# A change to a kernel

A Trainium2 kernel in raw Bass. Each change is traced through the code before it is run; then its result is given, and at the end why.

## The inputs

From the reference program:

~~~python
D_MODEL = 1024
BATCH = 1
SEQ = 512
DEPTH = 1
DEC_BATCH = 8
DEC_SEQ = 1
PAST_LEN = 2048
PAGE_SIZE = 128
H_A = 4
DK_A = 128
DV_A = 128
W_QK_A = H_A * DK_A
W_V_A = H_A * DV_A
C_CONV = 2 * W_QK_A + W_V_A
CONV_W = 4
CHUNK = 64
H_B = 8
HD_B = 64
W_B = H_B * HD_B
MOBA_BLOCK = 256
MOBA_TOPK = 3
Q_BLOCK = 64
ROPE_THETA = 500000.0
ROT_DIM = HD_B // 4
D_FF = 4 * D_MODEL
EPS = 1e-6
SPLIT_SIZES = (C_CONV, W_V_A, H_A, H_A, W_B, W_B, W_B, D_MODEL, D_MODEL)
N_IN = C_CONV + W_V_A + 2 * H_A + 3 * W_B + 2 * D_MODEL
F32 = jnp.float32
kernel_name = 'hybrid_gated_delta_moba_step'
_drawn_inputs = setup_inputs
def setup_inputs(seed: int = 0) -> dict:
    key = jax.random.key(seed)
    keys = jax.random.split(key, 20)
    n_pages = PAST_LEN // PAGE_SIZE
    n_pool = (DEC_BATCH * n_pages * 5) // 4
    def normal(k, shape, scale):
        return jax.random.normal(k, shape, F32) * scale
    def gain(k, shape):
        return 1.0 + normal(k, shape, 0.02)
    perm = jax.random.permutation(keys[4], n_pool)
    page_table = perm[:DEC_BATCH * n_pages].reshape(DEC_BATCH, n_pages).astype(jnp.int32)
    dt = jnp.exp(jax.random.uniform(keys[9], (DEPTH, H_A), F32, math.log(1e-3), math.log(1e-1)))
    return {
        'x_prompt': normal(keys[0], (BATCH, SEQ, D_MODEL), 1.0),
        'x_sample': normal(keys[1], (DEC_BATCH, DEC_SEQ, D_MODEL), 1.0),
        'cache_k': normal(keys[2], (DEPTH, n_pool, PAGE_SIZE, H_B, HD_B), 1.0),
        'cache_v': normal(keys[3], (DEPTH, n_pool, PAGE_SIZE, H_B, HD_B), 1.0),
        'page_table': page_table,
        'state_delta': normal(keys[5], (DEPTH, DEC_BATCH, H_A, DK_A, DV_A), 0.05),
        'state_conv': normal(keys[6], (DEPTH, DEC_BATCH, CONV_W - 1, C_CONV), 1.0),
        'norm1_w': gain(keys[7], (DEPTH, D_MODEL)),
        'w_in': normal(keys[8], (DEPTH, D_MODEL, N_IN), D_MODEL ** -0.5),
        'conv_w': normal(keys[10], (DEPTH, CONV_W, C_CONV), CONV_W ** -0.5),
        'a_log': jnp.log(jax.random.uniform(keys[11], (DEPTH, H_A), F32, 1.0, 16.0)),
        'dt_bias': dt + jnp.log(-jnp.expm1(-dt)),
        'delta_norm_w': gain(keys[12], (DEPTH, DV_A)),
        'w_proj_a': normal(keys[13], (DEPTH, W_V_A, D_MODEL), W_V_A ** -0.5),
        'w_proj_b': normal(keys[14], (DEPTH, W_B, D_MODEL), W_B ** -0.5),
        'w_out': normal(keys[15], (DEPTH, D_MODEL, D_MODEL), D_MODEL ** -0.5),
        'norm2_w': gain(keys[16], (DEPTH, D_MODEL)),
        'w_up': normal(keys[17], (DEPTH, D_MODEL, D_FF), D_MODEL ** -0.5),
        'w_down': normal(keys[18], (DEPTH, D_FF, D_MODEL), D_FF ** -0.5),
        'norm_f_w': gain(keys[19], (D_MODEL,)),
    }
def setup_inputs(seed=0):
    import zlib
    import numpy as np
    out = dict(_drawn_inputs(seed))
    spreads = {}
    factors = {'delta_norm_w': 65.478,
     'norm2_w': 9.353,
     'norm_f_w': 23.397,
     'cache_k': 4.447,
     'cache_v': 4.073}
    for name, (base, spread) in spreads.items():
        noise = np.random.default_rng([zlib.crc32(name.encode()), seed]).standard_normal(out[name].shape)
        drawn = base * np.exp(spread * noise) if base else spread * noise
        out[name] = jnp.asarray(drawn.astype(out[name].dtype))
    for name, factor in factors.items():
        out[name] = (out[name] * factor).astype(out[name].dtype)
    return out
~~~

## The kernel

This version passes the check below. Parts that the changes do not touch are left out, as marked.

~~~python
from contextlib import ExitStack
import numpy as np
import concourse.bass as bass
from concourse import mybir
ALU = mybir.AluOpType
ACT = mybir.ActivationFunctionType
AX = mybir.AxisListType
F32 = mybir.dt.float32
F32R = mybir.dt.float32r
I32 = mybir.dt.int32
U8 = mybir.dt.uint8
P = 128
DM = 1024
SEQ = 512
NS = 8
NT = SEQ + NS
KT = DM // P
# ... lines 18 to 20 left out
HA, DA = 4, 128
# ... lines 22 to 32 left out
CHUNK = 128
NCH = SEQ // CHUNK
# ... lines 35 to 59 left out
def delta_order():
    slots = [[(stage, c) for c in range(p, NCH, 2) for stage in STAGES] for p in range(2)]
    n = len(slots[0])
    order = []
    for i in range(n + LAG):
        if i < n:
            order.append(slots[0][i])
        if i >= LAG:
            order.append(slots[1][i - LAG])
    return order
GROUPS = NS * NPAGE // 2
ROUNDS = GROUPS // 2
U_C, U_Z, U_TURN = 13, 25, 7
# ... lines 73 to 94 stand in the diff
        fill[5 + half].append(("sm_kv", half))
        fill[6 + half].append(("sm_rows", half))
    for k in range(3):
# ... lines 98 to 104 stand in the diff
            if r == 15:
                fill[at + 2].append(("turn_values", 0))
    return fill
# ... lines 108 to 138 left out
def hybrid_step(nc, const_f, const_m, x_prompt, x_sample, cache_k, cache_v, page_table, state_delta, state_conv,
# ... lines 140 to 147 left out
    with ExitStack() as ctx:
        pos = [16512]
        def at(name, shape, dt=F32, offset=None):
# ... lines 151 to 176 left out
        ss = at("ss", [P, 8])
# ... lines 178 to 180 left out
        nbeta = at("nbeta", [P, 5, HA])
        gg = at("gg", [P, 5, HA])
        gt = at("gt", [P, 5, HA])
        gc = at("gc", [P, NCH, HA])
        egc = at("egc", [P, NCH, HA])
        glx = at("glx", [P, NCH, 2 * HA])
        ckb = at("ckb", [P, NCH, HA])
# ... lines 188 to 214 left out
        eps = at("eps", [P, 1])
# ... lines 216 to 259 left out
        An = at("An", [P, 2, HA, P], F32, d0 + 12288)
# ... lines 261 to 277 left out
        ps = ctx.enter_context(nc.psum_tensor("ps", [P, 8 * 512], F32))
        def bank(b, n=512, rows=P):
# ... lines 280 to 294 left out
        a_own, v_own, g_own = sem("a_own"), sem("v_own"), sem("g_own")
        w_split_hi, w_split_lo, unit_done = sem("w_split_hi"), sem("w_split_lo"), sem("unit_done")
        unit_out = sem("unit_out")
# ... lines 298 to 304 stand in the diff
            mh_out ml_out h_out sq2_out ssum_ready hx_h hx_l rel_out relsq_out uu_ready uh_out ul_out yt_turned
            hw_out yf_sums yf_root yf_inv ys_out ys_done y_act y_dve v_scaled vb_masked vb_turned att_norm att_turned""".split()
        S = {n: sem(n) for n in names}
        once = {
            "vector": """fw_out scr_out masks_out rope_q ba_out sp_in gate_ready gc_out own_out z_out0 z_out1
                z_out2 sm_ms ssr_in z_out3 sm_kq sm_bc sm_dlt sm_oms sel_red bias_ready lg_biased row_sums den_out
                sm_on sm_onl os_ready os_l inv_ready""".split(),
            "scalar": """sig_out sp_out egc_out sm_eg sm_tanh sm_sq ssr_out sm_rows0 sm_rows1 sm_osq tail_out0 tail_out1 tail_out2
                lg_exp own_exp sm_oroot sm_oh os_h""".split(),
# ... lines 314 to 324 left out
        def done(name):
            engine, i = once_at[name]
            return once_sem[engine], i + 1
# ... lines 328 to 348 left out
        def split_high(act, u, base=0):
# ... lines 350 to 353 left out
            act.activation(w_high[:, u % 2], w_raw[:, s], ACT.Copy).then_inc(S_hi, 1)
        def split_low(dve, u, base=0):
            dve.wait_ge(S_hi, base + (u + 1))
            dve.tensor_tensor(w_low[:, u % 2], w_raw[:, u % 4], w_high[:, u % 2].bitcast(F32),
                              ALU.subtract).then_inc(S_lo, 1)
# ... lines 359 to 391 left out
        def _(sp):
# ... lines 393 to 454 left out
            for g in range(groups, GROUPS):
                key_group(g)
                if g == groups + 1:
                    sp.wait_ge(S["pt_turned"], NA)
                    sp.wait_ge(S["att_pv"], NA)
                    sp.wait_ge(S["att_turned"], 4)
# ... lines 461 to 518 left out
        def _(g):
# ... lines 520 to 547 left out
            def new_row_taps():
                g.wait_ge(unit_out, U_C + NC12)
# ... lines 550 to 552 left out
                for i in range(CW - 1):
# ... lines 554 to 557 left out
                    else:
                        ins.then_inc(S["bd_out"], 1)
            def new_row_silu():
                g.wait_ge(*done("sm_tanh"))
                link(g.tensor_tensor(xp4[:, :, :, 0], xp4[:, :, :, 0], cvs[:], ALU.mult))
                g.tensor_tensor(cvs[:], cvs[:], xp4[:, :, :, 0], ALU.add).then_inc(S["bd_out"], 1)
            def new_row_factors():
                g.wait_ge(*done("sm_eg"))
                g.wait_ge(*done("gate_ready"))
                eye3 = bc(cf[0:NS, K_ID:K_ID + NS].rearrange("r (b o) -> r b o", o=1), [NS, NS, HA])
                g.tensor_tensor(bd64[:, 0:32].rearrange("r (b h) -> r b h", b=NS),
                                bc(eg8[:].rearrange("r (o h) -> r o h", o=1), [NS, NS, HA]), eye3, ALU.mult)\
# ... lines 570 to 575 stand in the diff
                if c >= 2:
                    g.wait_ge(S["o_sums"], c - 1)
                g.tensor_tensor(qkt[:, p], An[:, p], bc(cf[:, K_TRI:K_TRI + P].rearrange("p (o t) -> p o t", o=1), [P, HA, P]),
                                ALU.mult).then_inc(S["dec_t"], 1)
# ... lines 580 to 586 stand in the diff
                    behind[taken + keys_in_step(n)] = U_C + 2 + n // 2
                taken += keys_in_step(n)
# ... lines 589 to 600 stand in the diff
                    if b * 8 + r == 41:
# ... lines 602 to 607 stand in the diff
                        g.wait_ge(S_lo, behind[b * 8 + r])
                    g.wait_ge(kv_landed[r % 4], b * 64 + 32 * (r // 4 + 1))
# ... lines 610 to 615 left out
            for stage, c in delta_order():
                if stage == "decays" and c >= 2:
                    upper_decays(c)
                if stage == "turn":
# ... lines 620 to 624 left out
                    g.wait_ge(S["q_turned"], c + 1)
                    g.wait_ge(S["qg_scaled"], c + 1)
                    g.wait_ge(S["k_scaled"], c + 1)
# ... lines 628 to 633 stand in the diff
                        g.wait_ge(S["q_scaled"], c + 2)
                        g.tensor_tensor(q, q, wide(qks[:, c + 2, 0:HA]), ALU.mult).then_inc(S["q_scaled"], 1)
                        g.wait_ge(S["k_scaled"], c + 2)
                        g.tensor_tensor(k, k, wide(qks[:, c + 2, HA:]), ALU.mult).then_inc(S["k_scaled"], 1)
# ... lines 638 to 652 left out
        def _(act):
# ... lines 654 to 661 left out
            A(s1[:, 0:1], eps[:], ACT.Sqrt)
            for i, t in enumerate(TILES):
                n = P if t < 4 else NS
                act.wait_ge(x_landed[t], 16)
                A(junk[0:n, :], xin[0:n, t, :], ACT.Square, scale=DM ** -0.5, accum_out=ss[0:n, t:t + 1])\
                    .then_inc(S["x_squares"], 1)
                act.wait_ge(S["x_squares"], i + 1)
                A(rstd[0:n, t:t + 1], ss[0:n, t:t + 1], ACT.Sqrt, bias=eps[0:n]).then_inc(S["x_roots"], 1)
            act.wait_ge(S["xn_ready"], 1)
            A(xh[:, :, SEQ:NT], xn[:, 0, 0:KT * NS].rearrange("p (k b) -> p k b", k=KT), ACT.Copy)\
# ... lines 672 to 680 left out
            def kept_raw(i):
# ... lines 682 to 684 left out
                A(ht[:, 4 * part:4 * part + 4, t * P:t * P + n],
                  bank(7).rearrange("p (k c) -> p k c", k=4)[:, :, 0:n], ACT.Copy).then_inc(S["ht_out"], 1)
            def turned_out(m):
# ... lines 688 to 692 left out
                A(dst, src, ACT.Copy).then_inc(S["mt_out"], 1)
                A(mts[:, m * P:(m + 1) * P], bank(6, P, NS), ACT.Copy).then_inc(S["mts_out"], 1)
# ... lines 695 to 704 left out
            for u, (kind, j, _) in enumerate(UNITS1[:U_C]):
# ... lines 706 to 716 left out
                if kind in "qkv":
# ... lines 718 to 720 left out
                    A(mq[:, m % 2], mix_ps(u), ACT.Copy).then_inc(unit_out, 1)
                    if kind == "v":
                        act.wait_ge(unit_out, u + 1)
                        A(vnew_s[:, j], mq[:, m % 2, SEQ:NT], ACT.Copy).then_inc(S["vn_out"], 1)
                        act.wait_ge(S["vn_out"], j + 1)
                else:
                    A(baf[:], unit_ps(u % 2)[0:8, :], ACT.Copy).then_inc(unit_out, 1)
# ... lines 728 to 730 left out
                if u == 7:
                    act.wait_ge(*done("ba_out"))
                    A(beta[:], ba[:, :, 0:HA], ACT.Tanh, scale=0.5).then_inc(*did("sig_out"))
# ... lines 734 to 736 left out
                    A(gt[:], gt[:], ACT.Ln, bias=1.0).then_inc(*did("sp_out"))
                if U_TURN <= u:
                    head_out(u - U_TURN + u // 12)
                if u == 12:
                    split_high(act, 14)
                    act.wait_ge(*done("gc_out"))
                    A(egc[:], gc[:], ACT.Exp).then_inc(*did("egc_out"))
            def conv_taps(m):
                act.wait_ge(unit_done, U_C + m + 1)
# ... lines 746 to 749 left out
                A(tail[:, m], woven_ps(m)[:, SEQ - 3:NT], ACT.Copy).then_inc(unit_out, 1)
            def conv_tanh(m):
                act.wait_ge(S["conv_out"], m + 1)
                act.wait_ge(unit_out, U_C + m + 1)
                A(woven_ps(m)[:, 0:SEQ], cvr[:, m % 2], ACT.Tanh).then_inc(S["th_out"], 1)
            def z_tanh(m):
                act.wait_ge(unit_done, U_C + m + 1)
                A(zs[:, m - NC12], woven_ps(m), ACT.Tanh, scale=0.5).then_inc(unit_out, 1)
            def turned_probs(n):
# ... lines 759 to 762 left out
                A(probt[:, n % 2, 0:M], bank(6, M), ACT.Copy).then_inc(S["pt_out"], 1)
# ... lines 764 to 772 left out
            def attention_high(c):
                act.wait_ge(S["att_turned"], c + 1)
                if c == 0:
                    act.wait_ge(stored_kv, 64)
                A(onb_h[:, :, c * P:(c + 1) * P], turn_bank.rearrange("p (t c) -> p t c", t=4),
                  ACT.Copy).then_inc(S["onb_h_out"], 1)
# ... lines 779 to 781 left out
            for n in range(NA):
# ... lines 783 to 794 left out
                if n % 2:
                    if 1 <= m <= NC12:
                        conv_turned_out(m - 1)
                    split_high(act, U_C + m + 2)
# ... lines 799 to 804 left out
                if n == 24:
                    A(eg8[:], gg[0:NS, 4, :], ACT.Exp).then_inc(*did("sm_eg"))
                if n == 26:
                    act.wait_ge(S["bd_out"], 1)
                    A(xp4[:, :, :, 0], cvs[:], ACT.Tanh).then_inc(*did("sm_tanh"))
                if n == 28:
                    act.wait_ge(S["bd_out"], 2)
# ... lines 812 to 825 left out
                        .then_inc(stored_kv, 16)
                if h == TURN_AT and q_t >= 1:
                    attention_high(q_t - 1)
# ... lines 829 to 839 stand in the diff
                    load_unit(act, u + 4)
                act.wait_ge(unit_done, u + 1)
                if n == 3:
                    act.wait_ge(*done("sm_kv1"))
# ... lines 844 to 849 stand in the diff
            for i, (stage, c) in enumerate(delta_order()):
                p, rep = c % 2, c // 2
                lv = int(stage[-1]) if stage[-1].isdigit() else 0
                n_lv = (LEVELS - 1) * rep + lv
                X, Y = (by_head(b) for b in slot_banks(p))
                if stage == "decays":
# ... lines 856 to 869 stand in the diff
                    act.wait_ge(S["ktr_turned"], c + 1)
                    A(Em[:, p], Y, ACT.Copy).then_inc(S["kt_out"], 1)
                elif stage == "products":
                    act.wait_ge(S["qk_sums"], c + 1)
                    A(Dm[:, p], bc(ident.rearrange("p (o t) -> p o t", o=1), [P, HA, P]), ACT.Copy).then_inc(S["eye_in"], 1)
                elif stage == "start":
                    act.wait_ge(S["e_turned"], c + 1)
                    A(Em[:, p], Y, ACT.Copy).then_inc(S["e_out"], 1)
                    act.wait_ge(S["qg_turned"], c + 1)
                    A(qgt[:, p], X, ACT.Copy).then_inc(S["qgt_out"], 1)
                elif stage.startswith("left"):
                    if lv > 1:
                        act.wait_ge(S[f"lv_d{p}"], (LEVELS - 2) * rep + lv - 1)
                        if lv < LEVELS - 1:
                            A(Dm[:, p], Y, ACT.Copy).then_inc(S[f"lv_d_out{p}"], 1)
                        else:
                            A(Dm[0:64, p, :, 0:64], Y[0:64, :, 0:64], ACT.Copy).then_inc(S[f"lv_d_out{p}"], 1)
                    act.wait_ge(S[f"lv_q{p}"], n_lv)
                    if lv < LEVELS - 1:
                        A(sq_[p][:], X, ACT.Copy).then_inc(S[f"lv_q_out{p}"], 1)
                    else:
                        A(sq_[p][0:64, :, 64:P], X[0:64, :, 64:P], ACT.Copy).then_inc(S[f"lv_q_out{p}"], 1)
                elif stage == "inverse_k":
                    act.wait_ge(S["wt_sums"], c + 1)
                    A(Dm[:, p], X, ACT.Copy).then_inc(S["wt_out"], 1)
                elif stage == "new_v":
                    act.wait_ge(S["vn_sums"], c + 1)
                    A(An[:, p], Y, ACT.Copy).then_inc(S["vn_new"], 1)
# ... lines 898 to 903 left out
                elif stage == "keep_out":
# ... lines 905 to 907 left out
                    A(ona_h[:, :, c * P:(c + 1) * P], An[:, p], ACT.Copy).then_inc(S["ona_h_out"], 1)
                for what, k in filled[i]:
                    if what == "gate" and k % 4 == 3:
                        gate(k // 4)
                    elif what == "sm_rows":
                        act.wait_ge(*done(f"sm_kv{k}"))
                        act.wait_ge(S["k_prod"], 40)
                        A(srow[:, k], bank(6 + k, 512, S_ROWS), ACT.Copy).then_inc(*did(f"sm_rows{k}"))
# ... lines 916 to 918 left out
                    elif what == "sm_oroot":
                        act.wait_ge(*done("sm_oms"))
                        A(sn[:], sn[:], ACT.Sqrt).then_inc(*did("sm_oroot"))
                    elif what == "sm_oh":
                        act.wait_ge(*done("sm_on"))
                        A(ona_h[:, :, SEQ:NT], sn[:].rearrange("p (h b) -> p h b", h=HA), ACT.Copy).then_inc(*did("sm_oh"))
                    elif what == "lg_exp":
                        act.wait_ge(*done("lg_biased"))
                        A(lg[:], lg[:], ACT.Exp, scale=ATT_SCALE).then_inc(*did("lg_exp"))
                        A(own[:], own[:], ACT.Exp, scale=ATT_SCALE).then_inc(*did("own_exp"))
                    elif what == "tail_out":
                        act.wait_ge(*done(f"tail_turned{k}"))
                        act.wait_ge(S["k_prod"], 24)
                        A(cst[:, 512 * k:512 * k + 512], bank(6, 512, 3 + NS), ACT.Copy).then_inc(*did(f"tail_out{k}"))
# ... lines 933 to 936 left out
            act.wait_ge(S["s_out"], NCH)
            act.dma_start(sd_prompt[0, 0].rearrange("h d e -> d h e"), st[:, NCH % 2]).then_inc(stored, 16)
            act.wait_ge(S["ona_l_out"], NCH)
# ... lines 940 to 942 left out
            A(onb_h[:, :, SEQ:NT], s4[:, 0:32].rearrange("p (c b) -> p c b", c=4), ACT.Copy).then_inc(*did("os_h"))
            gate(15)
            for j in range(8):
                split_high(act, U_MERGE + j + 2)
                act.wait_ge(S["mix_ready"], j + 1)
                A(mh[:, j], mx_[:], ACT.Copy, scale=0.5).then_inc(S["mh_out"], 1)
            for j in range(8):
# ... lines 950 to 954 left out
                A(xh[:, j], ht[:, j], ACT.Copy, scale=fw[:, R_N2 + j:R_N2 + j + 1]).then_inc(S["hx_h"], 1)
            def mlp(g, last=False):
                for i in range(16):
                    if 1 <= i <= 8:
                        act.wait_ge(S["uu_ready"], g * 8 + i)
                        A(mh[:, i - 1], uu[:, (i - 1) % 2], ACT.Copy).then_inc(S["uh_out"], 1)
# ... lines 961 to 967 left out
                    if last and i >= 8:
# ... lines 969 to 973 left out
                        A(hw[:, j], ht[:, j], ACT.Copy, scale=fw[:, R_NF + j:R_NF + j + 1]).then_inc(S["hw_out"], 1)
# ... lines 975 to 981 left out
            A(ys[:], ps[0:NS, 2048:2048 + DM], ACT.Copy).then_inc(S["ys_out"], 1)
            act.wait_ge(S["yf_sums"], 1)
            A(rstd[:, 0:4], ps[:, 0:4], ACT.Sqrt, bias=eps[:], scale=1.0 / DM).then_inc(S["yf_root"], 1)
            A(rstd[0:NS, 4:5], ps[0:NS, 4:5], ACT.Sqrt, bias=eps[0:NS], scale=1.0 / DM).then_inc(S["yf_root"], 1)
# ... lines 986 to 992 left out
        def _(v):
# ... lines 994 to 1061 left out
            def conv(m):
                v.wait_ge(S["tap_out"], m + 1)
                v.wait_ge(unit_out, U_C + m + 1)
# ... lines 1065 to 1077 left out
            def z_silu(m):
                v.wait_ge(unit_out, U_C + m + 1)
# ... lines 1080 to 1082 left out
            for u, (kind, j, _) in enumerate(UNITS1[:U_C]):
# ... lines 1084 to 1097 left out
                if u == 10:
                    v.wait_ge(*done("gc_sums"))
                    v.tensor_copy(gc[:].rearrange("p c h -> p (c h)"), bank(7, NCH * HA)).then_inc(*did("gc_out"))
# ... lines 1101 to 1104 left out
                if u == 8:
# ... lines 1106 to 1112 left out
                    TS(nbeta[:], beta[:], -1.0, None, ALU.mult).then_inc(*did("gate_ready"))
# ... lines 1114 to 1116 left out
            def attention_low(c):
                v.wait_ge(S["onb_h_out"], c + 1)
                TT(onb_l[:, :, c * P:(c + 1) * P], turn_bank.rearrange("p (t c) -> p t c", t=4),
                   onb_h[:, :, c * P:(c + 1) * P].bitcast(F32), ALU.subtract).then_inc(S["onb_l_out"], 1)
            def normalise_rows(q_t):
                v.wait_ge(S["att_exp"], HB * (q_t + 1))
                if q_t:
                    v.wait_ge(S["att_norm"], q_t)
                link(v.reciprocal(rrs[:], rs[:, HB * q_t:HB * (q_t + 1)]))
                if q_t:
                    v.wait_ge(S["att_turned"], q_t)
                v.wait_ge(S["att_pv"], HB * (q_t + 1))
                TT(att_n[:].rearrange("p (h d) -> p h d", h=HB), rows_bank.rearrange("p (h d) -> p h d", h=HB),
                   bc(rrs[:].rearrange("p (h o) -> p h o", o=1), [P, HB, DB]), ALU.mult).then_inc(S["att_norm"], 1)
            def maxima(n):
# ... lines 1132 to 1136 left out
                v.tensor_reduce(nbias[:, n % 3:n % 3 + 1], score_bank(n, N), AX.X, ALU.max, negate=True)\
# ... lines 1138 to 1141 left out
            for n in range(NA):
# ... lines 1143 to 1148 left out
                if n % 2 == 0 and n:
                    split_low(v, U_C + m + 2)
                if n == 0:
                    v.wait_ge(S["rope_k"], 4)
                    v.tensor_reduce(own[:], otmp[:].rearrange("b (h d) -> b h d", d=DB), AX.X, ALU.add)\
# ... lines 1154 to 1164 left out
                if n >= 25 and n % 2:
                    c = (n - 25) // 2
                    v.wait_ge(S["sq_out"], c + 1)
                    v.tensor_reduce(qks[:, c], sqc[:], AX.X, ALU.add).then_inc(S["sq_red"], 1)
                if h == NORM_AT and q_t >= 1:
                    normalise_rows(q_t - 1)
                if h == TURN_AT and q_t >= 1:
                    attention_low(q_t - 1)
            v.wait_ge(*done("sm_sums"))
            TS(sn2[:], bank(4, 64), EPS, None, ALU.add).then_inc(*did("sm_ms"))
            v.wait_ge(S["sq_red"], NCH)
# ... lines 1176 to 1190 stand in the diff
                link(TT(cvs[:, 0:8].rearrange("p t b -> p (t b)"), cvs[:, 0:8].rearrange("p t b -> p (t b)"), sn2[:], ALU.mult))
                link(TS(cvs[:, 0:4], cvs[:, 0:4], Q_SCALE, None, ALU.mult))
                link(v.tensor_copy(kq[:, :, 0].rearrange("p (b h) -> p b h", h=HA), cvs[:, 4:8].rearrange(by_token)))
# ... lines 1194 to 1198 left out
            def new_outputs():
# ... lines 1200 to 1206 left out
                link(TT(d, d, cvs[:, 8:12].rearrange(by_token), ALU.subtract))
# ... lines 1208 to 1210 left out
                link(TT(by_token4(so[:]), o, by_token4(sn[:]), ALU.subtract))
                TS(by_token4(dl[:]), d, -1.0, None, ALU.mult).then_inc(*did("sm_dlt"))
            def new_means():
                v.wait_ge(*done("sm_osum"))
                TS(sn[:], bank(7, 32), 1.0 / DA, EPS, ALU.mult, ALU.add).then_inc(*did("sm_oms"))
            def new_gated():
                v.wait_ge(*done("sm_oroot"))
                link(v.reciprocal(sn[:], sn[:]))
                link(TT(so[:], so[:], sn[:], ALU.mult))
                STT(sn[:].rearrange("p (h b) -> p h b", h=HA), so[:].rearrange("p (b h) -> p h b", h=HA),
                    fw[:, R_DN:R_DN + 1], zs[:, :, SEQ:NT], ALU.mult, ALU.mult).then_inc(*did("sm_on"))
            def new_low():
                v.wait_ge(*done("sm_oh"))
                TT(ona_l[:, :, SEQ:NT], sn[:].rearrange("p (h b) -> p h b", h=HA), ona_h[:, :, SEQ:NT].bitcast(F32),
                   ALU.subtract).then_inc(*did("sm_onl"))
            def reduce_pages():
                for half in range(2):
# ... lines 1228 to 1231 left out
                    if half:
                        ins.then_inc(*did("sel_red"))
# ... lines 1234 to 1268 left out
            def sum_rows():
                v.wait_ge(*done("lg_exp"))
                link(v.tensor_reduce(s1[:], lg[:].rearrange("p b h g -> p (b h) g"), AX.X, ALU.add))
                v.wait_ge(*done("own_exp"))
                TT(s2[0:NS, :].rearrange("r (b h) -> r b h", b=NS),
                   bc(own[:].rearrange("r (o h) -> r o h", o=1), [NS, NS, HB]),
                   bc(cf[0:NS, K_ID:K_ID + NS].rearrange("r (b o) -> r b o", o=1), [NS, NS, HB]), ALU.mult).then_inc(*did("row_sums"))
            def denominators():
                v.wait_ge(*done("den_sums"))
                link(v.tensor_copy(s3[:], bank(7, 128)[:, 64:128]))
                v.reciprocal(s4[:], bank(7, 64)).then_inc(*did("den_out"))
# ... lines 1280 to 1301 left out
            for i, (stage, c) in enumerate(delta_order()):
# ... lines 1303 to 1306 left out
                X, Y = (head4(x) for x in slot_banks(p))
                if stage == "sums":
                    if c < 2:
# ... lines 1310 to 1317 stand in the diff
                    v.wait_ge(S["kt_out"], c + 1)
                    v.wait_ge(S["kk_sums"], c + 1)
                    v.wait_ge(S["dec_t"], c + 1)
                    for h in range(HA):
                        ins = STT(An[:, p, h], Y[:, h], nbeta[:, c, h:h + 1], An[:, p, h],
# ... lines 1323 to 1325 left out
                    TT(qkt[:, p], X, qkt[:, p], ALU.mult).then_inc(S["qkt_ready"], 1)
                    v.wait_ge(S["eye_in"], c + 1)
                    v.wait_ge(S["an_ready"], c + 1)
                    v.copy_predicated(Dm[:, p], rows(cm[:, 0, 0]), An[:, p]).then_inc(S["d_ready"], 1)
# ... lines 1330 to 1338 left out
                elif stage == "new_state":
                    v.wait_ge(S["s_sums"], c + 1)
                    if c == 0:
                        v.tensor_copy(st[:, 1], X).then_inc(S["s_out"], 1)
                    else:
                        v.wait_ge(S["s_out"], c)
                        v.wait_ge(S["gl_out"], c + 1)
                        v.wait_ge(S["o_sums"], c)
                        for h in range(HA):
                            ins = STT(st[:, (c + 1) % 2, h], st[:, c % 2, h], glx[:, c, h:h + 1],
                                      X[:, h], ALU.mult, ALU.add)
                        ins.then_inc(S["s_out"], 1)
                elif stage == "normalise":
                    v.wait_ge(S["osq_out"], c + 1)
                    link(v.tensor_reduce(on_st[:, p], sq_[p][:], AX.X, ALU.add))
# ... lines 1354 to 1358 left out
                elif stage == "keep_out":
# ... lines 1360 to 1365 left out
                    TT(ona_l[:, :, c * P:(c + 1) * P], An[:, p], ona_h[:, :, c * P:(c + 1) * P].bitcast(F32),
                       ALU.subtract).then_inc(S["ona_l_out"], 1)
# ... lines 1368 to 1418 left out
            TT(onb_l[:, :, SEQ:NT], s4[:, 0:32].rearrange("p (c b) -> p c b", c=4), onb_h[:, :, SEQ:NT].bitcast(F32),
               ALU.subtract).then_inc(*did("os_l"))
# ... lines 1421 to 1491 left out
        def _(pe):
# ... lines 1493 to 1609 left out
            def gate(n, first=0, last=KT):
                u = U_GATE + n
                if first == 0:
                    pe.wait_ge(S_lo, u + 1)
                    if n < 2:
                        pe.wait_ge(*done(f"z_out{2 + n}"))
                    else:
                        pe.wait_ge(S["gate_out"], n if n < GATES_DELTA else n - 1)
                end = product(pe, u, gate_ps(n), xh[:, first:last], xl[:, first:last], range(first, last),
                              whole=KT, first=first)
                if last == KT:
                    end.then_inc(unit_done, 1)
# ... lines 1622 to 1654 left out
            def turn_rows_out(q_t):
                pe.wait_ge(S["att_norm"], q_t + 1)
                pe.wait_ge(S["pt_out"], min(NA, HB * (q_t + 1) + TURN_AT + 1))
                turn4(6, [att_n[:, t * P:(t + 1) * P] for t in range(4)]).then_inc(S["att_turned"], 1)
# ... lines 1659 to 1669 left out
            for n in range(NA):
# ... lines 1671 to 1684 left out
                if n % 2 and 3 <= n <= 2 * NC12 + 1:
                    turn_conv((n - 3) // 2)
                if n % HB == TURN_AT and n >= HB:
# ... lines 1688 to 1697 stand in the diff
                    last = tr(bank(6, rows=3 + NS)[:, t * P:(t + 1) * P], tail[:, 4 * k + t, :], ident)
                last.then_inc(*did(f"tail_turned{k}"))
            def spread_factors():
                pe.wait_ge(S["att_norm"], 4)
                pe.wait_ge(S["bd_out"], 4)
# ... lines 1703 to 1728 left out
            def turn_scores():
                pe.wait_ge(S["k_red"], GROUPS)
                pe.wait_ge(S["onb_l_out"], 4)
                pe.wait_ge(*done("sm_oms"))
# ... lines 1733 to 1738 left out
            def turn_pages():
                pe.wait_ge(*done("sel_red"))
# ... lines 1741 to 1749 left out
            def sum_weights():
                pe.wait_ge(*done("row_sums"))
# ... lines 1752 to 1755 left out
            def turn_values(q):
                pe.wait_ge(S["vb_masked"], masked(4 * q + 3) + 1)
                if q == 0:
                    pe.wait_ge(*done("den_out"))
# ... lines 1760 to 1763 left out
            def value_round(n):
                b, part = divmod(n, 4)
                if n == 0:
                    pe.wait_ge(*done("lg_exp"))
                elif part == 0:
                    pe.wait_ge(S["vb_masked"], masked(b - 1))
                for g in (2 * n, 2 * n + 1):
                    pe.wait_ge(kv_landed[g % 4], 32 * (2 * NS + g // 4 + 1))
                    for i in range(2):
                        strip = 2 * (g % 2) + i
                        last = mm(bank(6)[32 * strip:32 * strip + 32, :],
                                  lg[:, b].rearrange("p h (s r) -> p r (h s)", r=4)[:, part],
                                  ring[:, g % 4, i, :], start=(part == 0), stop=(part == 3), skip_group_check=True)
                    last.then_inc(S["pv_done"], 1)
# ... lines 1778 to 1797 left out
            for i, (stage, c) in enumerate(delta_order()):
# ... lines 1799 to 1801 left out
                X, Y = slot_banks(p)
                def part(i):
                    return [tm[:, c, i * 512 + h * P:i * 512 + (h + 1) * P] for h in range(HA)]
                if stage == "sums":
# ... lines 1806 to 1808 left out
                        pe.wait_ge(*done("ssr_in"))
                        pe.wait_ge(S["gate_out"], 1)
                    heads(X, [(lambda h: bc(gg[:, c, h:h + 1], [P, P]), lambda h: cf[:, K_TRI:K_TRI + P])])\
# ... lines 1812 to 1818 stand in the diff
                    if c >= 2:
                        pe.wait_ge(S["on_gated"], c - 1)
                    turn_heads(Y, part(1)).then_inc(S["ktr_turned"], 1)
                elif stage == "products":
                    pe.wait_ge(S["kt_out"], c + 1)
                    heads(Y, [(lambda h: Em[:, p, h], lambda h: Em[:, p, h])]).then_inc(S["kk_sums"], 1)
                    heads(X, [(lambda h: Em[:, p, h], lambda h: Dm[:, p, h])]).then_inc(S["qk_sums"], 1)
                elif stage == "start":
                    pe.wait_ge(S["d_ready"], c + 1)
                    turn_heads(Y, [Dm[:, p, h] for h in range(HA)]).then_inc(S["e_turned"], 1)
                    pe.wait_ge(S["qg_scaled"], c + 1)
                    pe.wait_ge(S["qkt_ready"], c + 1)
                    turn_heads(X, [sq_[p][:, h] for h in range(HA)]).then_inc(S["qg_turned"], 1)
                elif stage.startswith("left"):
# ... lines 1833 to 1841 left out
                    if lv < LEVELS - 1:
                        diagonal_blocks(lv, X, An[:, p], Em[:, p]).then_inc(S[f"lv_q{p}"], 1)
                    else:
                        for h in range(HA):
                            last = mm(X[0:64, h * P + 64:(h + 1) * P], An[64:P, p, h, 0:64], Em[64:P, p, h, 64:P],
# ... lines 1847 to 1859 left out
                elif stage == "inverse_k":
                    pe.wait_ge(S[f"lv_e_out{p}"], (LEVELS - 1) * (rep + 1))
                    pe.wait_ge(S["k_ready"], c + 1)
# ... lines 1863 to 1872 left out
                elif stage == "new_state":
                    pe.wait_ge(S["vn_new"], c + 1)
                    heads(X, [(lambda h: tm[:, c, h * P:(h + 1) * P], lambda h: An[:, p, h])]).then_inc(S["s_sums"], 1)
                    from_state = [(lambda h: qgt[:, p, h], lambda h: st[:, c % 2, h])] if c else []
                    heads(Y, from_state + [(lambda h: qkt[:, p, h], lambda h: An[:, p, h])])\
# ... lines 1878 to 1881 left out
                for what, k in filled[i]:
                    if what == "gate":
                        gate(k // 4, 2 * (k % 4), 2 * (k % 4) + 2)
# ... lines 1885 to 1892 left out
                    elif what == "sel_turn":
                        turn_scores()
                    elif what == "sel2_turn":
                        turn_pages()
                    elif what == "bias":
                        spread_bias()
                    elif what == "den":
                        sum_weights()
                    elif what == "tail":
                        turn_tail(k)
                    elif what == "round":
# ... lines 1904 to 1910 stand in the diff
            gate(10)
            value_round(27)
            gate(11)
            value_round(28)
            gate(12)
            value_round(29)
            gate(13)
            value_round(30)
            gate(14)
            value_round(31)
            gate(15, 0, 4)
            turn_values(1)
            gate(15, 4, 8)
# ... lines 1924 to 1989 left out
def kernel(**inputs):
# ... lines 1991 to 1996 left out
    for name, a in named:
        a = np.ascontiguousarray(a)
        arrays[f"in_{name}"] = a
        args.append(nc.dram_tensor(f"in_{name}", a.shape, mybir.dt.from_np(a.dtype), kind="ExternalInput").ap())
    for i, shape in enumerate(_OUTS):
        args.append(nc.dram_tensor(f"out_{i}", shape, F32, kind="ExternalOutput").ap())
# ... lines 2003 to 2005 left out
~~~

## The check

Each version is built for the chip and then run in the instruction-level simulator with its race detector on. The run must end, and the outputs must be finite and agree with the reference within bounds. A version can fail by a data race, a semaphore race, a deadlock, NaN or inf, wrong values, a read of memory that it has not written, or a refusal by the build. The simulator fills memory that was never written with NaN and refuses most reads of bytes that still belong to an earlier tile.

## Change 1, to the kernel above

~~~diff
--- before.py
+++ after.py
@@ -73,22 +73,24 @@
 S_ROWS = 98
 NC12, NWOVEN = U_Z - U_C, N1 - U_C
 def keys_in_unit(u):
-    return 2 if 7 <= u < 12 else 0
+    return 2 if 5 <= u < 12 else 0
 def keys_in_step(n):
+    if n < 8 and n % 2:
+        return n // 5 % 2 if n < 7 else 0
     return 2 if n % 8 == 5 or n >= 24 and n % 2 else 1
 KEYS_BEFORE = sum(keys_in_unit(u) for u in range(U_C)) + sum(keys_in_step(n) for n in range(NA))
-ROUNDS_DELTA = 25
+ROUNDS_DELTA = 26
 GATES_DELTA = 9
 def delta_fill():
     fill = [[] for _ in range(len(delta_order()))]
     for i in range(GROUPS - KEYS_BEFORE):
-        fill[i + (i >= 2)].append(("key", i))
-    quarters = [0, 1, 1, 2, 2, 3, 3, 6, 8, 9, 10, 11, 13, 15, 18, 19, 20, 21, 22, 23, 36, 43, 44, 45, 46, 47, 48, 82, 83, 88, 89]
+        fill[i - (i >= 3)].append(("key", i))
+    quarters = [0, 1, 1, 2, 2, 3, 3, 6, 8, 9, 10, 11, 13, 14, 16, 17, 18, 19, 20, 21, 36, 43, 44, 45, 46, 47, 48, 82, 83, 88, 89]
     for i, at in enumerate(quarters):
         fill[at].append(("gate", 5 + i))
     for name, at in (("sm_prep", 2), ("sm_bcast", 4), ("sm_bc", 4), ("sm_turn", 8), ("sm_delta", 9), ("sm_osq", 10), ("sm_osum", 12),
-                     ("sm_oms", 13), ("sel_turn", 17), ("sel_red", 18), ("sel2_turn", 19), ("select", 20), ("bias", 22),
-                     ("lg_bias", 23), ("lg_exp", 23), ("row_sums", 24), ("den", 25), ("den_out", 26), ("sm_oroot", 36), ("sm_on", 37),
+                     ("sm_oms", 13), ("sel_turn", 15), ("sel_red", 16), ("sel2_turn", 17), ("select", 18), ("bias", 20),
+                     ("lg_bias", 21), ("lg_exp", 21), ("row_sums", 22), ("den", 23), ("den_out", 24), ("sm_oroot", 36), ("sm_on", 37),
                      ("sm_oh", 40), ("sm_onl", 41)):
         fill[at].append((name, 0))
     for half in range(2):
@@ -98,7 +100,7 @@
         fill[11 + k].append(("tail", k))
         fill[12 + k].append(("tail_out", k))
     for r in range(ROUNDS_DELTA):
-        at = 26 + 13 * r // 5
+        at = 24 + 13 * r // 5
         fill[at].append(("round", r))
         if r % 4 == 3:
             fill[at + 1].append(("mask", r // 4))
@@ -298,7 +300,7 @@
         names = """x_squares eps_set x_roots y_ready y_turned ht_turned ht_out xn_ready xh_out xl_out mq_turned mt_out mts_out vn_out rope_k
             k_prod k_red tap_out conv_out th_out silu_out tm_turned tm_out qk_turned qk_out att_sums att_max att_exp pt_turned
             pt_out att_pv onb_h_out onb_l_out sel_turned pv_done sq_out sq_red gb_sums
-            dec_in dec_n dec_t gl_in gl_out q_scaled qg_scaled k_scaled k_ready q_turned qt_out qg_turned
+            dec_in dec_n dec_t gl_out q_scaled qg_scaled k_scaled k_ready q_turned qt_out qg_turned
             qgt_out ktr_turned kt_out kk_sums an_ready qk_sums qkt_ready eye_in d_ready e_turned e_out lv_q0 lv_q1 lv_q_out0 lv_q_out1
             lv_e0 lv_e1 lv_e_out0 lv_e_out1 lv_d0 lv_d1 lv_d_out0 lv_d_out1 wt_sums wt_out vn_sums vn_new o_sums s_sums s_out osq_out on_ms on_root
             on_ready on_turned on_gated ona_h_out ona_l_out bd_out sd_out gate_out mix_ready
@@ -570,6 +572,9 @@
                     .then_inc(S["bd_out"], 1)
                 g.tensor_tensor(bd64[:, 32:64].rearrange("r (b h) -> r b h", b=NS),
                                 bc(beta[0:NS, 4:5, :], [NS, NS, HA]), eye3, ALU.mult).then_inc(S["bd_out"], 1)
+            def key_factors():
+                g.wait_ge(*done("egc_out"))
+                g.tensor_tensor(ckb[:], nbeta[:, 0:NCH], egc[:], ALU.mult).then_inc(S["bd_out"], 1)
             def upper_decays(c):
                 p = c % 2
                 g.wait_ge(S["dec_n"], c + 1)
@@ -580,7 +585,7 @@
             behind = {}
             taken = 0
             for u in range(U_C):
-                behind[taken + 1] = u + 3
+                behind[taken + 1] = u + (4 if u == U_C - 2 else 3)
                 taken += keys_in_unit(u)
             for n in range(NA):
                 if n and n % 2 == 0:
@@ -589,12 +594,13 @@
             behind[KEYS_BEFORE] = U_GATE + 2
             for b in range(NS):
                 for r in range(8):
-                    if b * 8 + r == 0:
+                    if b * 8 + r == 4:
                         g.wait_ge(S["rope_k"], 1)
-                    if b * 8 + r == 6:
+                    if b * 8 + r == 10:
                         rotate_keys()
                     if b * 8 + r == 8:
                         g.wait_ge(qb_rest, 16)
+                    if b * 8 + r == 12:
                         rotate_new_key()
                     if b * 8 + r == 38:
                         new_row_taps()
@@ -602,6 +608,7 @@
                         new_row_silu()
                     if b * 8 + r == 43:
                         new_row_factors()
+                        key_factors()
                     if b * 8 + r in (KEYS_BEFORE + 4, KEYS_BEFORE + 9):
                         upper_decays((b * 8 + r - KEYS_BEFORE) // 9)
                     if b * 8 + r in behind:
@@ -628,6 +635,7 @@
                     g.wait_ge(S["gl_out"], c + 1)
                     link(g.tensor_tensor(q, k, wide(glx[:, c, HA:]), ALU.mult))
                     g.wait_ge(S["ktr_turned"], c + 1)
+                    g.wait_ge(S["bd_out"], 5)
                     g.tensor_tensor(k, k, wide(ckb[:, c]), ALU.mult).then_inc(S["k_ready"], 1)
                     if c < 2:
                         q, k = (by_head(tm[:, c + 2, i * 512:(i + 1) * 512]) for i in range(2))
@@ -829,11 +837,10 @@
             act.wait_ge(*done("ssr_in"))
             A(qks[:], qks[:], ACT.Sqrt)
             A(sn2[:], sn2[:], ACT.Sqrt).then_inc(*did("ssr_out"))
-            attention_high(3)
+            A(ss[:, 0:1], eps[:], ACT.Tanh)
             act.wait_ge(S["pt_turned"], NA)
             act.wait_ge(S["att_pv"], NA)
             act.wait_ge(S["tm_turned"], NC12)
-            act.wait_ge(S["att_turned"], 4)
             def gate(n):
                 u = U_GATE + n
                 if n < 12:
@@ -844,6 +851,7 @@
                 A((gate_a if n < 8 else gate_b)[:, n % 8], gate_ps(n), ACT.Tanh, scale=0.5).then_inc(S["gate_out"], 1)
                 split_high(act, u + 2)
             gate(0)
+            attention_high(3)
             def by_head(ap):
                 return ap.rearrange("p (h c) -> p h c", h=HA)
             filled = delta_fill()
@@ -856,14 +864,14 @@
                     act.wait_ge(S["gb_sums"], c + 1)
                     if c >= 2:
                         act.wait_ge(S["ona_l_out"], c - 1)
-                    A(glx[:, c, 0:HA], X[:, :, P - 1], ACT.Copy).then_inc(S["dec_in"], 1)
+                    A(glx[:, c, 0:HA], X[:, :, P - 1], ACT.Exp).then_inc(S["dec_in"], 1)
                     for h in range(HA):
                         last = A(An[:, p, h], X[:, h], ACT.Abs, scale=-1.0, bias=gc[:, c, h:h + 1])
                     last.then_inc(S["dec_in"], 1)
                     act.wait_ge(S["dec_in"], 2 * c + 2)
                     A(An[:, p], An[:, p], ACT.Exp, scale=-1.0).then_inc(S["dec_n"], 1)
-                    act.wait_ge(S["gl_in"], c + 1)
-                    A(glx[:, c], glx[:, c], ACT.Exp).then_inc(S["gl_out"], 1)
+                    act.wait_ge(S["dec_n"], c + 1)
+                    A(glx[:, c, HA:], An[:, p, :, P - 1], ACT.Copy).then_inc(S["gl_out"], 1)
                 elif stage == "turn":
                     act.wait_ge(S["q_turned"], c + 1)
                     A(Dm[:, p], X, ACT.Copy).then_inc(S["qt_out"], 1)
@@ -1176,15 +1184,13 @@
             TS(qks[:], qks[:], EPS, None, ALU.add).then_inc(*did("ssr_in"))
             z_silu(NWOVEN - 1)
             reduce_keys(n_red, 1)
-            normalise_rows(3)
             split_low(v, U_GATE + 1)
-            attention_low(3)
             v.wait_ge(*done("ssr_out"))
             link(v.reciprocal(qks[:], qks[:]))
             link(TS(qks[:, :, 0:HA], qks[:, :, 0:HA], Q_SCALE, None, ALU.mult))
-            v.wait_ge(*done("egc_out"))
-            link(TT(ckb[:], nbeta[:, 0:NCH], egc[:], ALU.mult))
+            normalise_rows(3)
             reduce_keys(n_red + 1, 1)
+            attention_low(3)
             by_token = "p h b -> p b h"
             def new_rows():
                 link(v.reciprocal(sn2[:], sn2[:]))
@@ -1310,8 +1316,6 @@
                         TT(q, q, wide(qks[:, c, 0:HA]), ALU.mult).then_inc(S["q_scaled"], 1)
                         TT(k, k, wide(qks[:, c, HA:]), ALU.mult).then_inc(S["k_scaled"], 1)
                 elif stage == "decays":
-                    v.wait_ge(S["dec_in"], 2 * c + 1)
-                    TT(glx[:, c, HA:], glx[:, c, 0:HA], gc[:, c], ALU.subtract).then_inc(S["gl_in"], 1)
                     v.wait_ge(S["q_scaled"], c + 1)
                     TT(sq_[p][:], q, wide(egc[:, c]), ALU.mult).then_inc(S["qg_scaled"], 1)
                 elif stage == "products":
@@ -1688,10 +1692,9 @@
                     turn_rows_out(n // HB - 1)
             gate(0, 0, 2)
             pv_prompt(NA - 1)
-            gate(0, 2, 6)
+            gate(0, 2, 8)
+            gate(1, 0, 2)
             turn_rows_out(3)
-            gate(0, 6, 8)
-            gate(1, 0, 2)
             def turn_tail(k):
                 pe.wait_ge(*done(f"tail_out{k - 1}" if k else "sm_dlt"))
                 for t in range(4):
@@ -1812,7 +1815,6 @@
                         .then_inc(S["gb_sums"], 1)
                 elif stage == "turn":
                     pe.wait_ge(S["q_scaled"], c + 1)
-                    pe.wait_ge(S["gl_in"], c + 1)
                     pe.wait_ge(S["dec_in"], 2 * c + 2)
                     turn_heads(X, part(0)).then_inc(S["q_turned"], 1)
                     pe.wait_ge(S["k_scaled"], c + 1)
@@ -1904,7 +1906,6 @@
                         value_round(k)
                     elif what == "turn_values":
                         turn_values(k)
-            value_round(25)
             pe.wait_ge(S["on_gated"], NCH)
             gate(9)
             value_round(26)
~~~

### Trace

1. Hunks in order.
   - Key schedule: `keys_in_unit` starts at 5; `keys_in_step` thins odd n < 8. `ROUNDS_DELTA` 26; fill slots for keys, gate quarters, the select/bias/den chain and rounds move.
   - Names: `gl_in` removed.
   - GpSimd: `key_factors` writes `ckb` and raises `bd_out` a fifth time; `behind` for u = 11 becomes u + 4; rope waits and rotations move four groups later; `bd_out` ≥ 5 is waited before `k *= ckb`.
   - ACT: `ss[:, 0:1]` written by a Tanh; the `att_turned` wait is dropped; `attention_high(3)` follows `gate(0)`; `glx` is built from Exp of X and from column P-1 of An.
   - DVE: `normalise_rows(3)` and `attention_low(3)` move; `egc_out` wait, `ckb` product and `glx` subtraction go.
   - PE: `gate(1, 0, 2)` precedes `turn_rows_out(3)`; `gl_in` wait goes; `value_round(25)` enters the fill.

2. Does the key count still add up? Units: before 5 × 2 = 10, after 7 × 2 = 14. Steps 1, 3, 5, 7: before 1+1+2+1 = 5, after 0+0+1+0 = 1. The sum is unchanged. With NA = 32, KEYS_BEFORE = 14 + 5 + 18 + 12 = 49. GROUPS, taking 16 pages per row, is 64, so 15 remain. They sit at 0, 1, 2, 2, 3 … 13, so the last reduction precedes `sel_turn` at 15, whose `k_red` wait asks for GROUPS.

3. `behind` by hand: u ≤ 5 leaves [1] = 8; u = 6 [3] = 9; u = 10 [11] = 13; u = 11 [13] = 15; u = 12 [15] = 15; n = 2 [16] = 16; n = 4 [17] = 17; n = 8 [20] = 19. Could [13] = 15 deadlock? It needs unit 14 split, and ACT does `split_high(act, 14)` at u = 12. DVE is stuck only if it reduces group 13 before its low split. After the loop it still reduces `n_red` and `n_red + 1`, then 15 in the fill, so n_red = 47 and the reductions trail by two groups. Group 13 then falls after unit 12. The DVE unit body is left out, so this is a consistency, not a proof.

4. Rope moves. DVE at n = 0 waits `rope_k` ≥ 4, which needs `rotate_new_key`, now before group 12. After the unit loop 14 − 2 = 12 groups are reduced, as formerly 10 − 2 = 8 against group 8; the relation is kept. `qb_rest` is still awaited at group 8, where row b = 1 starts. Do groups 0 to 3 need the `rope_k` ≥ 1 wait, formerly at group 0? Who makes the first increment, and how row 0's query is awaited, lies in left-out lines. The wait still precedes `rotate_keys` by six groups. This remains an open risk. An earlier first group also depends on when `rope_q` is issued, likewise left out.

5. `ckb`. It reads `nbeta`, covered by `g.wait_ge(*done("gate_ready"))` in `new_row_factors`, issued just before; `nbeta` carries that increment. `egc` is covered by the wait in `key_factors`. All operands are SBUF. Increments 1 to 5 of `bd_out` all come from GpSimd, whose queue the Trainium skill calls strict FIFO per core; each core takes its share in order, so the fifth completes after the fourth, and PE's wait for 4 is unambiguous. The reader waits 5. No printed line on another engine reads `ckb`.

6. DVE loses `egc_out` yet reads `egc[:, c]` in `decays`. It waits `done("ssr_out")`, a later count on the same scalar once-semaphore, issued after `egc_out`. Ordered.

7. `glx` values. An = exp(−|gc − X|). In column P-1, X is the last cumulative decay, which is no greater than gc, so the entry is exp(gl − gc), exactly the former upper half. The lower half is Exp of X directly. `dec_in` still gets two increments per chunk, and `A(An..., ACT.Exp)` still waits 2c + 2. The copy waits `dec_n` ≥ c + 1; c runs 0, 1, 2, 3.

8. Who overwrites An after that copy? DVE in `products` waits `kt_out` ≥ c + 1, issued on ACT after the copy; ScalarE is strict FIFO. GpSimd's `upper_decays` only reads An. PE's `turn` overwrites X and still waits `dec_in` ≥ 2c + 2, which covers both reads of X. GpSimd's read of the upper half and DVE's `new_state` use `gl_out`.

9. Without the `dec_in` wait, is DVE's write to `sq_` loose? For c < 2, DVE has passed `attention_low(3)`, which waits `onb_h_out` 4, raised on ACT after `pt_turned`, `att_pv`, `tm_turned` and `att_turned` 4. For c ≥ 2, DVE has already reduced `sq_` of chunk c − 2 after `osq_out` and, in `keep_out`, has waited `on_turned`, which PE raises after its last read of `sq_`. Covered.

10. `gate(0)` on ACT before `att_turned` 4: it writes `gate_a[:, 0]` and `w_high`. Whether `gate_a` shares bytes with `att_n` is in left-out allocation lines. `attention_high` keeps its own `att_turned` wait, and `decays` comes after it, so An, Dm and Em keep their protection.

11. The tail cycle: PE gate(0), pv(31), `gate(1, 0, 2)`, then `turn_rows_out(3)`, which needs `att_norm` 4. DVE runs `z_silu`, `reduce_keys`, `split_low(U_GATE + 1)`, waits `ssr_out`, then `normalise_rows(3)`. Gate 1's waits (`z_out3`, S_lo) are produced before `normalise_rows`. ACT raises `ssr_out` before its gate wait, and its `split_high(U_C + 15 + 2)` came at n = 31. Then ACT does gate(0) and waits `att_turned`. No cycle. Gate 1's PSUM is freed by `z_out3`, while the row transposes use bank 6, which `turn_rows_out` still guards with `pt_out`.

12. `ss[:, 0:1]`: earlier readers are ACT's own square roots, all long completed; `eps` was set at the start. No later printed read needs column 0.

13. Fill dependencies: `sel_turn` 15, `sel_red` 16, `sel2_turn` 17, `select` 18, `bias` 20, `lg_exp` 21, `den` 23, `den_out` 24, round 0 at 24. The once order per engine is kept (`tail_out2` at 14 before `lg_exp`). Round 0 reuses bank 6 after `lg_exp`, later on ACT than `tail_out2`. Rounds: r = 23 at 83, mask at 84; r = 24 at 86 waits that mask; r = 25 at 24 + 65 = 89, an index the quarters already use. Round 25 still precedes gate(9).

14. `upper_decays(1)` precedes group 58, now reduced at index 8. It needs chunk 1's decays on ACT at index LAG + 3. LAG is left out; the cluster of gate quarters at 43 to 48 suits a lag near 4, giving index 7. A much larger lag could stall, but the old slot was 10, only two later.

15. Weighing. No certain fault appears. Open risks, in the order met, are `rope_k` at group 4, the earlier key start, and `gate_a` ahead of `att_turned`. The riskiest new access is ACT's read of An column P-1, closed by `act.wait_ge(S["dec_n"], c + 1)` before it and DVE's `kt_out` wait after it. The forecast is that the version passes.

Verdict before the run: it passes the check (chance of passing: 76 in 100).

### Result

The version passed the check.

## Why change 1 passed

A near version failed with a data race:

~~~text
PsumBankConflict: PSUM bank conflict (core 0): Activation READ(ps) and the earlier DVE READ(ps) both use PSUM bank 2, partitions 0-31, and nothing orders them: the earlier instruction is DVE instruction #282 and engine Activation is only synchronized with DVE instructions through #275.
Prior Instruction I-5003 : DVE TensorTensor wait:S[gb_sums]>=1 out=[dt.float32@glx_77_set+4:[[32, 128], [1, 4]]] in=[dt.float32@ps_set+1151:[[4096, 128], [128, 4]], dt.float32@gc_75_set:[[16, 128], [1, 4]]] op=AluOpType.subtract  update:S[gl_in]++1
[cut]
~~~

From that version to this one (the hunks that bear on the fault; 4 others are left out):

~~~diff
--- before.py
+++ after.py
@@ -871,6 +871,6 @@
                     act.wait_ge(S["dec_in"], 2 * c + 2)
                     A(An[:, p], An[:, p], ACT.Exp, scale=-1.0).then_inc(S["dec_n"], 1)
-                    act.wait_ge(S["gl_in"], c + 1)
-                    A(glx[:, c], glx[:, c], ACT.Exp).then_inc(S["gl_out"], 1)
+                    act.wait_ge(S["dec_n"], c + 1)
+                    A(glx[:, c, HA:], An[:, p, :, P - 1], ACT.Copy).then_inc(S["gl_out"], 1)
                 elif stage == "turn":
                     act.wait_ge(S["q_turned"], c + 1)
~~~

The weakest place is the decay factor in stage `decays`. Both halves of `glx` come from column `P - 1` of `X`, a PSUM bank.

In the near version, DVE read that column itself: the message shows a TensorTensor subtract with inputs `ps` and `gc` and its output in the upper half of `glx`, behind `gb_sums` alone. ACT reads the same bank behind the same wait, in its write of `glx[:, c, 0:HA]` and four Abs passes. The message gives the DVE read as `ps_set+1151`, which is 2 × 512 + 127: bank 2, column 127. It says that ACT is synchronised with DVE only through #275, while the read is #282. The ACT instruction is cut, so it is likely one of those five.

The kernel before the change let DVE wait `dec_in` and read `glx` in SBUF. This version drops the DVE operation. ACT takes Exp of `X` for one half and, after `act.wait_ge(S["dec_n"], c + 1)`, copies An's last column for the other. Since An = exp(-|gc - X|) and the last cumulative decay is the lowest, the value is the same.

The rule is in the message and in the Trainium skill's PSUM page: ScalarE and VectorE may not touch one bank and quadrant at once, reads included.

The trace in hindsight. The forecast was right. Steps 7 and 8 decided it: ACT makes both halves of `glx`, PE's `turn` still waits `dec_in` 2c + 2, and An's last column is read between `dec_n` and `kt_out`. Neither step asked whether DVE and ACT could meet in the bank, which is the near version's fault.

The recounts agree: 49 keys before, 15 left, rounds at 83, 86 and 89, group 58 at index 8.

Steps 3, 4, 10 and 14 rested on left-out lines: the DVE unit body, the rope waits, the place of `gate_a`, and `LAG` with the stage list. The pass settles these doubts for the simulator; a chip was not run.

To carry over. When a change moves a small computation between ScalarE and VectorE, list every read of its PSUM bank by both engines: two reads behind the same producer's semaphore are not ordered with each other.
